# A change to a kernel

A Trainium2 kernel in raw Bass. Each change is traced through the code before it is run; then its result is given, and at the end why.

## The inputs

From the reference program:

~~~python
D_MODEL = 1024
BATCH = 1
SEQ = 1024
DEPTH = 1
DEC_BATCH = 8
DEC_SEQ = 8
PAST_LEN = 8192
PAGE_SIZE = 128
D_MIX = D_MODEL
RG_WIDTH = D_MIX // 2
RG_HEADS = 8
RG_HEAD_DIM = RG_WIDTH // RG_HEADS
CONV_WIDTH = 4
RG_C = 8.0
GLA_WIDTH = D_MIX - RG_WIDTH
GLA_HEADS = 4
GLA_DV = GLA_WIDTH // GLA_HEADS
GLA_DK = GLA_DV // 2
GLA_KEY_WIDTH = GLA_HEADS * GLA_DK
GLA_GATE_RANK = 16
GLA_GATE_NORMALIZER = 16.0
GLA_CHUNK = 32
D_FF = 2816
N_MEM = 256
XA_HEADS = 4
XA_HEAD_DIM = D_MODEL // XA_HEADS
EPS = 1e-6
OFF_RG_X = 0
OFF_RG_Y = OFF_RG_X + RG_WIDTH
OFF_Q = OFF_RG_Y + RG_WIDTH
OFF_K = OFF_Q + GLA_KEY_WIDTH
OFF_V = OFF_K + GLA_KEY_WIDTH
OFF_G = OFF_V + GLA_WIDTH
OFF_A = OFF_G + GLA_WIDTH
D_IN = OFF_A + GLA_GATE_RANK
kernel_name = "hymba_rglru_gla_macaron_memxattn_step"
~~~

The reference program's inputs, by name, type and shape:

~~~text
x_prompt: float32 [1, 1024, 1024]
x_sample: float32 [8, 8, 1024]
cache_mem_k: float32 [8, 256, 4, 256]
cache_mem_v: float32 [8, 256, 4, 256]
state_conv: float32 [8, 3, 512]
state_rglru: float32 [8, 512]
state_gla: float32 [8, 4, 64, 128]
mem_prompt: float32 [1, 256, 1024]
ffn1_norm: float32 [1024]
ffn1_w_gate: float32 [1024, 2816]
ffn1_w_up: float32 [1024, 2816]
ffn1_w_down: float32 [2816, 1024]
mix_norm: float32 [1024]
w_in: float32 [1024, 2576]
conv_w: float32 [4, 512]
conv_b: float32 [512]
rg_w_a: float32 [8, 64, 64]
rg_b_a: float32 [8, 64]
rg_w_x: float32 [8, 64, 64]
rg_b_x: float32 [8, 64]
rg_lambda: float32 [512]
rg_out_norm: float32 [512]
gla_w_a2: float32 [16, 256]
gla_b_a2: float32 [256]
gla_out_norm: float32 [128]
w_out: float32 [1024, 1024]
xattn_norm: float32 [1024]
mem_norm: float32 [1024]
w_cq: float32 [1024, 1024]
w_ck: float32 [1024, 1024]
w_cv: float32 [1024, 1024]
w_co: float32 [1024, 1024]
ffn2_norm: float32 [1024]
ffn2_w_gate: float32 [1024, 2816]
ffn2_w_up: float32 [1024, 2816]
ffn2_w_down: float32 [2816, 1024]
final_norm: float32 [1024]
~~~

## The kernel

This version passes the check below. Parts that the changes do not touch are left out, as marked.

~~~python
from contextlib import ExitStack
import concourse.bass as bass
from concourse import mybir
P = 128
D = 1024
KT = D // P
FF = 2816
FT = FF // P
SEQ, NSEQ, TS = 1024, 8, 8
SAMPLE = NSEQ * TS
TOK = SEQ + SAMPLE
MEM = 256
HEADS = 4
RANK = 16
# ... lines 15 to 17 left out
NS = [384, 384, 320]
NMAX = 384
# ... lines 20 to 35 left out
ITS = FT // 2
FFN_TILES = 6 * ITS
STAGE_TILES = {"rg": (0, 8), "gla": (8, 12), "out": (20, 8), "memk": (28, 8), "memv": (36, 8), "cq": (44, 8), "co": (52, 8)}
STAGES = [("rg", 0), ("gla", 0), ("rg", 1), ("out", 0), ("gla", 1), ("rg", 2), ("out", 1), ("gla", 2),
          ("memk", 0), ("memv", 0), ("out", 2), ("cq", 0), ("co", 0), ("cq", 1), ("co", 1), ("cq", 2), ("co", 2)]
FIRST = {}
_t = 0
for _s in STAGES:
    FIRST[_s] = _t
# ... lines 45 to 50 stand in the diff
    def __init__(self, kind, n, groups, rows, N, outs):
        self.kind, self.n, self.groups, self.rows, self.N, self.outs = kind, n, groups, rows, N, outs
        self.T = (N + P - 1) // P
NORMS = {}
AFTER_XA = [("xan", 1), ("xan", 2), ("ffn2", 0)]
def _norm(kind, n):
# ... lines 57 to 67 left out
    before = list(NORMS.values())
# ... lines 69 to 77 left out
TURN = {}
# ... lines 79 to 162 left out
def program(nc, a, out):
# ... lines 164 to 166 left out
    with ctx:
        def at(name, shape, offset, dtype=F32):
            offset = (offset + 31) // 32 * 32
            size = 4
            for s in shape[1:]:
                size *= s
            assert offset + size <= end, (name, offset + size - end)
            return nc.alloc_sbuf_tensor_at(name, shape, dtype, offset=offset), offset + size
        x, o = at("x", [P, KT, TOK], base)
        sq, o = at("sq", [P, 4, NMAX], o)
        cst, o = at("cst", [P, NC_A], o)
        vec, o = at("vec", [P, NV], o)
# ... lines 179 to 189 stand in the diff
            a_hi[n], o = at(f"a_hi{n}", [P, KT, NS[n]], o, F32R)
            a_lo[n], o = at(f"a_lo{n}", [P, KT, NS[n]], o, F32R)
        h_hi, h_lo = [None] * 2, [None] * 2
        frow, _ = at("frow", [P, 4, TOK], o)
# ... lines 194 to 197 left out
        sq_b, _ = at("sq_b", [P, 4, NMAX], o - 4 * 2 * NMAX)
# ... lines 199 to 203 left out
        S, _ = at("S", [P, 8, 2, P], hole_hi)
        qm, q = at("qm", [P, 2, KT, SAMPLE], hole_hi)
        pt0, _ = at("pt0", [P, 2 * HEADS, P], q)
        cmix, q = at("cmix", [P, NCONST - NC_A], hole_lo)
        pt1, _ = at("pt1", [P, 2 * HEADS, P], q)
# ... lines 209 to 213 left out
        pr, _ = at("pr", [P, 2, HEADS, MEM], hole_raw)
        assert q <= operands
        o = operands
        xn_hi, o = at("xn_hi", [P, KT, NMAX], o, F32R)
        xn_lo, o2 = at("xn_lo", [P, KT, NMAX], o, F32R)
# ... lines 219 to 221 left out
        s0_b, _ = at("s0_b", [P, 2, 2, P], q)
        I, _ = at("I", [P, 4, NMAX], o + 4 * 4 * NMAX)
        o = o2
        mo_lo, o2 = at("mo_lo", [P, KT, NMAX], o, F32R)
        s0_a, _ = at("s0_a", [P, NSEQ - 2, 2, P], o)
        Z, q = at("Z", [P, 2, NMAX], o)
        E_, _ = at("E_", [P, 2, NMAX], q)
        T_, _ = at("T_", [P, 4, NMAX], o + 4 * 4 * NMAX)
        osb, _ = at("osb", [P, 4, NMAX], o + 4 * 4 * NMAX)
        qa, _ = at("qa", [P, KT, NMAX], o)
# ... lines 232 to 237 left out
        memx, _ = at("memx", [P, KT, MEM], o2)
# ... lines 239 to 243 left out
        w_al_hi, o = at("w_al_hi", [P, KT, RANK], o, F32R)
# ... lines 245 to 254 left out
        R, o = at("R", [P, 4, NMAX], o)
# ... lines 256 to 266 left out
        def sem(name):
            return ctx.enter_context(nc.semaphore(name))
        raw_in = [sem(f"raw_in{k}") for k in range(6)]
        x_in = [sem(f"x_in{n}") for n in range(3)]
        const_in, mix_in, mem_in, state_in, s0_in = [sem(k) for k in ("const_in", "mix_in", "mem_in", "state_in", "s0_in")]
# ... lines 272 to 277 stand in the diff
        squared, summed, sq_used = sem("squared"), sem("summed"), sem("sq_used")
        scaled, normed = sem("scaled"), sem("normed")
        bank_full = [sem(f"bank_full{b}") for b in range(8)]
        bank_free = [sem(f"bank_free{b}") for b in range(8)]
        dve_chain, act_chain = sem("dve_chain"), sem("act_chain")
        lam_done, wal_done = sem("lam_done"), sem("wal_done")
        taps_in, taps_out = sem("taps_in"), sem("taps_out")
        conv_done, mult_ready, rg_out = sem("conv_done"), sem("mult_ready"), sem("rg_out")
        decay_done, root_mult, y_done = sem("decay_done"), sem("root_mult"), sem("y_done")
        soft_done, eneg_done, edb_done, silug_done = [sem(k) for k in ("soft_done", "eneg_done", "edb_done", "silug_done")]
        b_out, db_out, qk_out = sem("b_out"), sem("db_out"), sem("qk_out")
        max_done, pr_done, ohi_done = sem("max_done"), sem("pr_done"), sem("ohi_done")
        qm_done, ss_done, sv_done = sem("qm_done"), sem("ss_done"), sem("sv_done")
# ... lines 291 to 293 left out
        def fill_wait(eng, *key):
            b, used, _ = TURN[key]
            if used:
                eng.wait_ge(bank_free[b], used)
        def full_wait(eng, *key):
            b, _, filled = TURN[key]
# ... lines 300 to 304 left out
        def read_wait(eng, *key):
            b, used, _ = TURN[key]
# ... lines 307 to 318 left out
        GATE_UP_STEPS = 6 * ITS
        DOWNS = 3 * KT * ITS
        def wait_source(eng, kind, n):
            if kind == "ffn1":
                eng.wait_ge(x_in[n], 16)
            elif kind == "mix":
                eng.wait_ge(x_added, DOWNS - 3 * KT + KT * (n + 1))
# ... lines 326 to 335 left out
            elif kind == "ffn2":
                eng.wait_ge(evicted, FIRST["co", n] + 8)
            elif kind == "fin":
                eng.wait_ge(x_added, 2 * DOWNS - 3 * KT + KT * (n + 1))
        def squares(kind, q):
            return sq_b if kind == "fin" and q else sq
        def rows_apart(kind, n):
            return kind in ("ffn1", "fin") or kind == "ffn2" and n > 0
        @block.sync
        def _(sp):
            def load_x(n):
                sp.dma_start(x[:, :, tokens(n)], a["x"].rearrange("(k p) t -> p k t", p=P)[:, :, tokens(n)]).then_inc(x_in[n], 16)
# ... lines 348 to 368 stand in the diff
                        sp.wait_ge(ss_done, i - 2)
                    elif i - 3 == NSEQ - 1:
                        full_wait(sp, "sc", 2, 2, 1)
                    else:
# ... lines 373 to 381 stand in the diff
                    sp.dma_start(cmix[:, :], a["consts"][:, NC_A:NCONST]).then_inc(mix_in, 16)
                    sp.dma_start(bd[:, :, :], a["gates"]).then_inc(mix_in, 16)
                    sp.dma_start(w_a2[:, :], a["w_a2"]).then_inc(mix_in, 16)
# ... lines 385 to 396 stand in the diff
                    read_wait(sp, "kv", 2, 1, 3)
                    sp.dma_start(out["s_s"][:, 0:NSEQ - 2], s0_a[:, :, :, :]).then_inc(states_stored, 16)
                    sp.dma_start(out["s_s"][:, NSEQ - 2:NSEQ], s0_b[:, :, :, :]).then_inc(states_stored, 16)
                    sp.dma_start(out["s_p"], S[:, (SEQ // CH) % 8, :, :]).then_inc(states_stored, 16)
                if t == FIRST["out", 2] + 3:
                    sp.wait_ge(evicted, FIRST["memv", 0] + 8)
                    sp.dma_start(out["mem_k"], kmem[:, :, :]).then_inc(stored, 16)
                    sp.dma_start(out["mem_v"], vmem[:, :, :]).then_inc(stored, 16)
# ... lines 405 to 413 stand in the diff
                    if h == 0:
                        sp.wait_ge(normed, p.out0 + 1)
                    else:
                        read_wait(sp, "rb", "fin", n, 0)
                    sp.dma_start(out["y"].rearrange("(k p) t -> p k t", p=P)[:, 4 * h:4 * h + 4, tokens(n)], yb[:, 4 * h:4 * h + 4, tokens(n)])\
                      .then_inc(y_stored, 16)
            sp.wait_ge(y_stored, 16 * 6)
        @block.gpsimd
        def _(pool):
            def low(slot_, count):
# ... lines 424 to 434 stand in the diff
            pool.wait_ge(evicted, FIRST["rg", 2] + 4)
# ... lines 436 to 444 stand in the diff
            def link(ins):
                chain[0] += 1
                ins.then_inc(act_chain, 1)
                act.wait_ge(act_chain, chain[0])
            def prep(slot_, uses):
                act.wait_ge(raw_in[slot_], 16 * uses)
                nc.scalar.activation(w_hi_sb[:, slot_, :], raw[:, slot_, :], ACT.Copy).then_inc(w_hi, 1)
            mix_uses = MIX_TILES // RING
# ... lines 453 to 463 stand in the diff
                    if q == 0:
                        wait_source(act, kind, n)
                        before = [k for k, v in NORMS.items() if v.index == p.index - 1]
                        if before and not rows_apart(*before[0]):
                            act.wait_ge(normed, p.out0)
                    if kind == "fin":
                        act.wait_ge(sq_used, p.sq0 + q - 1)
                        act.wait_ge(hid_done, 2 * GATE_UP_STEPS)
                    elif p.sq0 + q:
                        act.wait_ge(sq_used, p.sq0 + q)
                    nc.scalar.activation(squares(kind, q)[:, :, 0:p.N], norm_source(kind, n, q), ACT.Square).then_inc(squared, 1)
            def norm_root(kind, n):
                p = NORMS[kind, n]
                act.wait_ge(sq_used, p.sq0 + p.quads)
                m = p.groups * p.T
                if p.index >= 2:
                    act.wait_ge(scaled, p.index - 1)
                ins = nc.scalar.activation(st[:, p.index % 2, 0, 0:m], bank("st", kind, n)[:, 0:m], ACT.Sqrt, bias=vec[:, V_EPS:V_EPS + 1],
                                           scale=1.0 / (P * p.rows))
                release(ins, "st", kind, n)
            def norm(kind, n):
                norm_squares(kind, n)
                norm_root(kind, n)
            def ffn(f):
                kinds = (("ffn1", "mix"), ("ffn2", "fin"))[f]
                def step(q0, s, first):
                    _, n = ffn_step(first, s)
                    act.wait_ge(gu_done, f * GATE_UP_STEPS + q0 + s + 1)
                    if f or not first or s >= 2:
                        act.wait_ge(h_done, f * GATE_UP_STEPS + q0 + s - 1)
                    N = NS[n]
                    nc.scalar.activation(sil[:, s % 2, 0:N], ps[:, 4 + 2 * (s % 2), 0:N], ACT.Silu).then_inc(silu_done, 1)
                def body(it, first, last):
                    q0 = 6 * it
                    if first:
                        if f == 0:
# ... lines 500 to 507 stand in the diff
                        norm_root(kinds[0], 1)
                    step(q0, 0, first)
# ... lines 510 to 541 stand in the diff
                    body(it, False, False)
                body(ITS - 1, False, True)
            act.wait_ge(const_in, 32)
            ffn(0)
# ... lines 546 to 557 stand in the diff
                N = NS[n]
                if j in (4, 5):
                    if j == 4:
                        act.wait_ge(wal_done, 2)
# ... lines 562 to 596 left out
            def gla_gate(n):
                N = NS[n]
                act.wait_ge(evicted, FIRST["gla", n] + 12)
# ... lines 600 to 617 left out
            def states():
                act.wait_ge(rg_out, 3)
                act.wait_ge(taps_out, 2)
                act.dma_start(memx[:, :, :], a["mem"].rearrange("(k p) t -> p k t", p=P)).then_inc(mem_in, 16)
# ... lines 622 to 624 left out
                act.dma_start(out["conv_p"], taps_p[:, :, :]).then_inc(stored, 16)
                act.dma_start(out["conv_s"], taps_s[:, :, :, :]).then_inc(stored, 16)
# ... lines 627 to 633 stand in the diff
                        rg_act(n, j)
                    if j == 4:
# ... lines 636 to 639 left out
                    if j == 8 and n < 2:
                        norm_squares("mix", n + 1, (1,))
                if n < 2:
                    norm_root("mix", n + 1)
                gla_keys(n, 0)
                if n == 2:
                    states()
# ... lines 647 to 699 stand in the diff
                act.wait_ge(max_done, i + 1)
                if i >= 2:
                    full_wait(act, "pt", (i - 2) // TT, (i - 2) % TT, 1)
                for h in range(HEADS):
                    ins = nc.scalar.activation(pr[0:w, i % 2, h, :], bank("sc", n, t, h // 2)[0:w, (h % 2) * MEM:(h % 2 + 1) * MEM], ACT.Exp,
# ... lines 705 to 714 left out
            def out_hi(n, t):
                w = P if NPROMPT[n] > t * P else SAMPLE
                if w == P:
                    for q in range(2):
                        full_wait(act, "pv", n, t, q)
                        nc.scalar.activation(mo_hi[:, 4 * q:4 * q + 4, t * P:t * P + P],
                                             bank("pv", n, t, q)[:, :].rearrange("p (a i) -> p a i", a=4), ACT.Copy).then_inc(ohi_done, 1)
                    return
                for q in range(2):
                    full_wait(act, "pv", n, t, q)
                    ins = nc.scalar.activation(pr[0:SAMPLE, (TT * n + t) % 2, 2 * q:2 * q + 2, :],
                                               bank("pv", n, t, q)[0:SAMPLE, :].rearrange("p (a i) -> p a i", a=2), ACT.Copy)
                    release(ins, "pv", n, t, q)
                full_wait(act, "ot", 2)
                nc.scalar.activation(mo_hi[:, :, t * P:t * P + w], bank("ot", 2)[:, 0:8 * w].rearrange("p (a i) -> p a i", a=8), ACT.Copy)\
# ... lines 730 to 742 stand in the diff
                softmax(n, 2)
                probs_copy(n, 1)
                out_hi(n, 0)
# ... lines 746 to 755 stand in the diff
        @block.vector
        def _(dve):
# ... lines 758 to 782 left out
            def norm_rows(kind, n, between=None):
# ... lines 784 to 787 left out
                for half in range(p.groups * p.rows // 4):
                    for r in range(4):
                        row = 4 * half + r
# ... lines 791 to 809 left out
                    src = rowbuf
# ... lines 811 to 814 left out
                    if kind == "rgo":
                        hi, lo = mo_hi[:, 0:4, 0:N], mo_lo[:, 0:4, 0:N]
                    elif kind == "glo":
                        hi, lo = mo_hi[:, 4:8, 0:N], mo_lo[:, 4:8, 0:N]
                    elif kind in ("ffn1", "ffn2"):
                        hi, lo = a_hi[n][:, rows, :], a_lo[n][:, rows, :]
                    else:
                        hi, lo = xn_hi[:, rows, 0:N], xn_lo[:, rows, 0:N]
                    link(nc.vector.tensor_copy(hi, src))
                    nc.vector.tensor_tensor(lo, src, hi.bitcast(F32), ALU.subtract).then_inc(normed, 1)
                    dve.wait_ge(normed, p.out0 + half + 1)
                    if between and half == 0:
                        between()
            def norm_wait_free(kind, n):
                if kind == "mix" and n == 0:
                    dve.wait_ge(gu_done, GATE_UP_STEPS)
                if kind == "mix" and n:
                    dve.wait_ge(tile_done, FIRST["gla", n - 1] + 12)
                if kind == "mem":
                    dve.wait_ge(tile_done, FIRST["gla", 2] + 12)
                if kind == "rgo" and n == 2:
                    dve.wait_ge(states_stored, 16 * 3)
                if kind == "xan":
                    if n == 0:
                        dve.wait_ge(tile_done, FIRST["memv", 0] + 8)
                    else:
                        dve.wait_ge(tile_done, FIRST["cq", n - 1] + 8)
                if kind == "ffn2" and n == 0:
                    dve.wait_ge(tile_done, FIRST["cq", 2] + 8)
            def norm(kind, n):
                norm_head(kind, n)
                norm_wait_free(kind, n)
                norm_rows(kind, n)
            def ffn(f):
                G, X, Q = f * GATE_UP_STEPS, f * DOWNS, 3 * KT
                kinds = (("ffn1", "mix"), ("ffn2", "fin"))[f]
                def body(it, first, last=False):
                    q0 = 6 * it
                    for s in range(6):
# ... lines 854 to 867 left out
                        dve.wait_ge(silu_done, G + q0 + s + 1)
                        if f or not first or s >= 2:
                            dve.wait_ge(hid_done, G + q0 + s - 1)
                        nc.vector.tensor_tensor(hf[:, s % 2, 0:N], sil[:, s % 2, 0:N], ps[:, b + 1, 0:N], ALU.mult).then_inc(h_done, 1)
                        if f or not first:
                            dve.wait_ge(down_done, X + Q * it - Q + KT * (n + 1))
                        dve.wait_ge(h_done, G + q0 + s + 1)
                        nc.vector.tensor_copy(h_hi[ft][:, tokens(n)], hf[:, s % 2, 0:N]).then_inc(hhi_done, 1)
                        dve.wait_ge(hhi_done, G + q0 + s + 1)
                        nc.vector.tensor_tensor(h_lo[ft][:, tokens(n)], hf[:, s % 2, 0:N], h_hi[ft][:, tokens(n)].bitcast(F32), ALU.subtract)\
                          .then_inc(hid_done, 1)
                    for n in range(3):
                        def add(m):
                            d = X + Q * it + KT * n + m
                            dve.wait_ge(down_done, d + 1)
# ... lines 883 to 897 left out
                body(0, True)
                with dve.Fori(1, ITS - 1) as it:
# ... lines 900 to 918 stand in the diff
                    if j < 4:
                        np_ = NPROMPT[n]
                        if n == 2:
                            nc.vector.tensor_copy(xs[:, j, :, 3:3 + TS], ps[:, t % RING, np_:N].rearrange("p (b t) -> p b t", t=TS))
                        ins = nc.vector.tensor_copy(xbuf[:, j, 3:3 + np_], ps[:, t % RING, 0:np_])
# ... lines 924 to 935 left out
            def evict_values(n):
                t = FIRST["gla", n]
                dve.wait_ge(tile_done, t + 4)
# ... lines 939 to 944 left out
            def rg_conv(n):
                np_, N = NPROMPT[n], NS[n]
                dve.wait_ge(evicted, FIRST["rg", n] + 4)
# ... lines 948 to 995 left out
            def low_rank(n):
                N = NS[n]
                full_wait(dve, "low", n)
                ins = nc.vector.tensor_copy(al[:, 0:N], bank("low", n)[0:RANK, 0:N])
# ... lines 1000 to 1022 left out
            def gla_scaled(n):
# ... lines 1024 to 1026 left out
                dve.wait_ge(evicted, FIRST["gla", n] + 8)
# ... lines 1028 to 1073 left out
            dve.wait_ge(down_done, DOWNS)
# ... lines 1075 to 1080 left out
            dve.wait_ge(wal_done, 1)
            nc.vector.tensor_tensor(w_al_lo[:, :, :], R[:, 0, 0:KT * RANK].rearrange("p (k r) -> p k r", k=KT),
                                    w_al_hi[:, :, :].bitcast(F32), ALU.subtract).then_inc(wal_done, 1)
# ... lines 1084 to 1092 left out
            link(nc.vector.tensor_scalar(rgc[:, 4, :], vec[:, V_LAM:V_LAM + 4], -1.0, 0.0, ALU.mult, ALU.max))
            link(nc.vector.tensor_tensor(rgc[:, 3, :], rgc[:, 3, :], rgc[:, 4, :], ALU.add))
            link(nc.vector.tensor_scalar(rgc[:, 5, :], rgc[:, 3, :], 8.0, None, ALU.mult))
# ... lines 1096 to 1103 stand in the diff
                    evict("gla", n, j)
                    if n < 2 and j in (5, 10):
                        norm_sum("mix", n + 1, j // 10)
# ... lines 1107 to 1113 left out
                if n < 2:
                    norm_wait_free("mix", n + 1)
# ... lines 1116 to 1118 left out
                    norm_rows("mix", n + 1, first_half_of_tile_1)
# ... lines 1120 to 1135 left out
                else:
# ... lines 1137 to 1140 left out
                    norm_wait_free("mem", 0)
# ... lines 1142 to 1154 left out
                    for j in range(5, 8):
                        evict("memk", 0, j)
                    norm_head("glo", n)
# ... lines 1158 to 1165 stand in the diff
                        ins.then_inc(evicted, 4)
                    norm_sum("xan", 0, 0)
                for j in range(8 if n < 2 else 4):
# ... lines 1169 to 1207 left out
            def sample_queries(lo, hi):
                if lo == 0:
                    dve.wait_ge(evicted, FIRST["cq", 2] + 8)
# ... lines 1211 to 1218 left out
            norm_wait_free("xan", 0)
# ... lines 1220 to 1222 left out
            for n in range(3):
                beside = AFTER_XA[n]
# ... lines 1225 to 1242 left out
                norm_wait_free(*beside)
# ... lines 1244 to 1248 left out
            dve.wait_ge(evicted, MIX_TILES)
# ... lines 1250 to 1255 left out
        def _(pe):
# ... lines 1257 to 1276 left out
            def norm_spread(kind, n):
                p = NORMS[kind, n]
                if kind == "mix" and n:
                    pe.wait_ge(evicted, FIRST["gla", n - 1] + 12)
# ... lines 1281 to 1289 left out
            def norm(kind, n):
                norm_stats(kind, n)
# ... lines 1292 to 1298 stand in the diff
                        ft, n = ffn_step(first, s)
                        if first and s == 0 and f == 0:
                            norm("ffn1", 0)
                        if first and s in (0, 2):
                            norm_stats(kinds[0], n + 1, (0,))
                        if first and ft == 0:
                            pe.wait_ge(normed, NORMS[kinds[0], n].out0 + 1)
                        if n == 0:
                            pe.wait_ge(w_lo, T0 + 6 * it + 2 * ft + 2)
                        if f or not first or s >= 2:
                            pe.wait_ge(h_done, G + 6 * it + s - 1)
                        for u in range(2):
                            w = 2 * ft + u
                            for k in range(KT):
                                if first and ft == 0 and u == 0 and k == 4:
                                    pe.wait_ge(normed, NORMS[kinds[0], n].out0 + 2)
                                c = slice(k * P, k * P + P)
                                ins = split_mm(ps[:, 4 + 2 * (s % 2) + u, 0:NS[n]], w_hi_sb[:, w, c], w_lo_sb[:, w, c],
                                               a_hi[n][:, k, :], a_lo[n][:, k, :], k == 0, k == KT - 1)
                            if u:
                                ins.then_inc(gu_done, 1)
                            if first and s in (0, 2) and u == 0:
                                norm_stats(kinds[0], n + 1, (1,))
                            if first and s in (0, 2) and u:
                                norm_spread(kinds[0], n + 1)
                    pe.wait_ge(w_lo, T0 + 6 * it + 6)
                    for n in range(3):
                        pe.wait_ge(hid_done, G + 6 * it + (2 * n + 2 if first else 3 + n + 1))
                        for m in range(KT):
                            if last and n == 1 and m == 4:
                                pe.wait_ge(h_done, G + GATE_UP_STEPS)
                                norm_stats(kinds[1], 0, (0,))
                            if last and n == 2 and m == 4:
                                norm_spread(kinds[1], 0)
                            if f or not first or KT * n + m >= 4:
                                pe.wait_ge(x_added, X + Q * it + KT * n + m - 3)
                            c = slice(m * P, m * P + P)
                            for ft in range(2):
                                ins = split_mm(ps[:, m % 4, 0:NS[n]], w_hi_sb[:, 4 + ft, c], w_lo_sb[:, 4 + ft, c],
                                               h_hi[ft][:, tokens(n)], h_lo[ft][:, tokens(n)], ft == 0, ft == 1)
                            ins.then_inc(down_done, 1)
                        if last and n == 1:
                            norm_stats(kinds[1], 0, (1,))
                body(0, True)
# ... lines 1343 to 1350 stand in the diff
                    if norm_of and k in (0, 4):
                        pe.wait_ge(normed, NORMS[norm_of].out0 + k // 4 + 1)
                    c = slice(k * P, k * P + P)
                    ins = split_mm(ps[:, k4, 0:N], w_hi_sb[:, k4, c], w_lo_sb[:, k4, c], hi[:, k, 0:N], lo[:, k, 0:N],
                                   k == 0, k == KT - 1)
                ins.then_inc(tile_done, 1)
# ... lines 1357 to 1371 stand in the diff
                        for i in range((N + P - 1) // P):
                            r = slice(i * P, min(N, i * P + P))
                            w = r.stop - r.start
                            nc.tensor.matmul(ps[0:w, i, :], hi[:, k, r], w_hi_sb[:, k4, c], start=(k == 0), stop=False)
                            nc.tensor.matmul(ps[0:w, i, :], lo[:, k, r], w_hi_sb[:, k4, c], start=False, stop=False)
                            ins = nc.tensor.matmul(ps[0:w, i, :], hi[:, k, r], w_lo_sb[:, k4, c], start=False, stop=(k == KT - 1))
                    ins.then_inc(tile_done, 1)
# ... lines 1379 to 1384 left out
            def low_rank(n):
                N = NS[n]
                if n == 0:
                    pe.wait_ge(wal_done, 2)
                fill_wait(pe, "low", n)
# ... lines 1390 to 1393 left out
            def decay_logits(n):
                N = NS[n]
                read_wait(pe, "low", n)
# ... lines 1397 to 1414 left out
                        ins = nc.tensor.matmul(bank("at", n, t, e)[0:w, p * w:p * w + w], qk[rows, 2 + p, cols], qk[rows, p, cols],
                                               start=True, stop=True)
# ... lines 1417 to 1431 left out
            def gla_b(n, t):
# ... lines 1433 to 1448 left out
                for p in range(2):
                    for at_, width, state in parts:
                        last = p == 1 and at_ + width == w
# ... lines 1452 to 1471 left out
            pe.wait_ge(x_added, DOWNS)
            tiles(FIRST["rg", 0], 2, xn_hi, xn_lo, NS[0], ("mix", 0))
            for n in range(3):
                low_rank(n)
                token_tiles(FIRST["gla", n], xn_hi, xn_lo, NS[n])
                decay_logits(n)
                gates(n)
                tiles(FIRST["gla", n] + 4, 1, xn_hi, xn_lo, NS[n])
                if n < 2:
                    norm_stats("mix", n + 1, (0,))
                tiles(FIRST["gla", n] + 8, 1, xn_hi, xn_lo, NS[n])
                if n < 2:
                    norm_stats("mix", n + 1, (1,))
                    norm_spread("mix", n + 1)
                gla_a(n, 0)
                gla_a(n, 1)
                if n == 2:
                    pe.wait_ge(evicted, FIRST["gla", 2] + 12)
                    norm_stats("mem", 0, (0,))
# ... lines 1491 to 1497 stand in the diff
                    norm_stats("rgo", n)
                    gla_b(n, 1)
# ... lines 1500 to 1509 left out
                else:
                    norm_stats("mem", 0, (1,))
                    gla_a(n, 2)
# ... lines 1513 to 1519 stand in the diff
                    gla_sample_kv(0, 4)
                    memk_tile(2)
# ... lines 1522 to 1542 left out
            def scores(n, t):
                i = TT * n + t
                if t == 0:
                    pe.wait_ge(evicted, FIRST["cq", n] + 8)
# ... lines 1547 to 1623 left out
            for n in range(3):
                beside = AFTER_XA[n]
                tiles(FIRST["cq", n], 1, xn_hi, xn_lo, NS[n], ("xan", n))
                norm_stats(*beside, (0,))
                tiles(FIRST["cq", n] + 4, 1, xn_hi, xn_lo, NS[n])
# ... lines 1629 to 1650 left out
                    tiles(FIRST["co", n], 2, mo_hi, mo_lo, NS[n])
                else:
                    tiles(FIRST["co", n], 2, mo_hi, mo_lo, NS[n])
# ... lines 1654 to 1659 left out
def kernel(**inputs):
# ... lines 1661 to 1673 left out
    rg, q, k, v, g, low = np.split(w_in, [1024, 1280, 1536, 2048, 2560], axis=1)
    mix_tiles = np.concatenate([tiles(rg), wide(v), tiles(q), tiles(k), tiles(g), tiles(i["w_out"]), tiles(i["w_ck"]), wide(i["w_cv"]),
# ... lines 1676 to 1733 left out
~~~

## The check

Each version is built for the chip and then run in the instruction-level simulator with its race detector on. The run must end, and the outputs must be finite and agree with the reference within bounds. A version can fail by a data race, a semaphore race, a deadlock, NaN or inf, wrong values, a read of memory that it has not written, or a refusal by the build. The simulator fills memory that was never written with NaN and refuses most reads of bytes that still belong to an earlier tile.

## Change 1, to the kernel above

~~~diff
--- before.py
+++ after.py
@@ -45,6 +45,9 @@
     _t += STAGE_TILES[_s[0]][1]
 MIX_TILES = _t
 RING = 4
+ROWS = sum(v[1] for v in STAGE_TILES.values())
+STAGED = ROWS // (ITS - 1)
+assert STAGED * (ITS - 1) == ROWS and STAGED == 6
 def ffn_step(first, s):
     return (s % 2, s // 2) if first else (s // 3, s % 3)
 class Norm:
@@ -179,11 +182,14 @@
         rgc, o = at("rgc", [P, 8, 4], o)
         st, o = at("st", [P, 2, 2, 12], o)
         o = (o + 63) // 64 * 64
-        w_hi_sb, o = at("w_hi_sb", [P, 6, 1024], o, F32R)
-        ffn_lo = o
-        w_lo_sb, o = at("w_lo_sb", [P, 6, 1024], o, F32R)
-        raw, o = at("raw", [P, 6, 1024], o)
-        operands = o
+        w_sb, ffn_end = at("w_sb", [P, 2, 6, 1024], o, F32R)
+        w_raw, _ = at("w_raw", [P, 2, 6, 1024], o)
+        w_hi_sb, w_lo_sb, raw = w_sb[:, 0], w_sb[:, 1], w_raw[:, 1]
+        ffn_lo = o + 6 * 4096
+        st_w, _ = at("st_w", [P, 3, 2, 1024], ffn_end, F32R)
+        st_raw, operands = at("st_raw", [P, 3, 2, 1024], ffn_end)
+        o = operands
+        split = nc.dram_tensor("split", [ROWS, P, 2, 1024], F32, kind="Internal").ap()
         yb, _ = at("yb", [P, KT, TOK], operands)
         a_hi, a_lo = [None] * 3, [None] * 3
         for n in range(3):
@@ -272,6 +278,8 @@
         kc_in = [sem(f"kc_in{k}") for k in range(3)]
         stored, states_stored, y_stored = sem("stored"), sem("states_stored"), sem("y_stored")
         w_hi, w_lo = sem("w_hi"), sem("w_lo")
+        stage_in, stage_out = [sem(f"stage_in{k}") for k in range(3)], [sem(f"stage_out{k}") for k in range(3)]
+        stage_hi, stage_lo = sem("stage_hi"), sem("stage_lo")
         gu_done, silu_done, h_done, hhi_done, hid_done = [sem(k) for k in ("gu_done", "silu_done", "h_done", "hhi_done", "hid_done")]
         down_done, x_added = sem("down_done"), sem("x_added")
         tile_done, evicted = sem("tile_done"), sem("evicted")
@@ -348,21 +356,54 @@
             load_x(0)
             sp.dma_start(cst[:, :], a["consts"][:, 0:NC_A]).then_inc(const_in, 16)
             sp.dma_start(vec[:, 0:NV], a["vectors"]).then_inc(const_in, 16)
-            def ffn_loads(f, it, first):
+            def ffn_load(f, it, k):
                 src = [a[f"ffn{f + 1}_{w}"] for w in ("gate", "up", "gate", "up", "down", "down")]
+                half = (0, 0, 1, 1, 0, 1)[k]
+                sp.dma_start(raw[:, k, :], src[k][bass.ds(2 * it + half, 1), :, :].rearrange("a p n -> p (a n)")).then_inc(raw_in[k], 16)
+            def stage_load(it, j):
+                if not (isinstance(it, int) and it == 0 and j < 3):
+                    sp.wait_ge(stage_out[j % 3], 16 * (2 * it + j // 3))
+                sp.dma_start(st_raw[:, j % 3, 1, :], a["mix_tiles"][bass.ds(STAGED * it + j, 1), :, :].rearrange("a p n -> p (a n)"))\
+                  .then_inc(stage_in[j % 3], 16)
+            def stage_store(it, j):
+                sp.wait_ge(stage_lo, STAGED * it + j + 1)
+                sp.dma_start(split[bass.ds(STAGED * it + j, 1), :, :, :].rearrange("a p h n -> p (a h) n"), st_w[:, j % 3, :, :].bitcast(F32))\
+                  .then_inc(stage_out[j % 3], 16)
+            def ffn_loads(f):
+                G, X = f * GATE_UP_STEPS, f * DOWNS
                 for k in range(6):
-                    if not first:
-                        sp.wait_ge(w_lo, f * (FFN_TILES + MIX_TILES) + 6 * it + k - 5)
-                    elif f and k < RING:
-                        sp.wait_ge(w_lo, FFN_TILES + MIX_TILES - RING + k + 1)
+                    if f and k < RING:
+                        sp.wait_ge(tile_done, MIX_TILES - RING + k + 1)
                     elif f and k == RING:
                         sp.wait_ge(evicted, MIX_TILES)
                         sp.wait_ge(stored, 16 * 5)
                     elif k in (2, 4):
                         load_x(k // 2)
-                    half = (0, 0, 1, 1, 0, 1)[k]
-                    sp.dma_start(raw[:, k, :], src[k][bass.ds(2 * it + half, 1), :, :].rearrange("a p n -> p (a n)"))\
-                      .then_inc(raw_in[k], 16)
+                    ffn_load(f, 0, k)
+                def body(it, first):
+                    if f == 0:
+                        for j in range(3):
+                            stage_load(it, j)
+                    sp.wait_ge(gu_done, G + 6 * it + (5 if first else 3))
+                    ffn_load(f, it + 1, 0)
+                    ffn_load(f, it + 1, 1)
+                    if f == 0:
+                        for j in range(3):
+                            stage_store(it, j)
+                        for j in range(3, 6):
+                            stage_load(it, j)
+                    sp.wait_ge(gu_done, G + 6 * it + 6)
+                    ffn_load(f, it + 1, 2)
+                    ffn_load(f, it + 1, 3)
+                    if f == 0:
+                        for j in range(3, 6):
+                            stage_store(it, j)
+                    sp.wait_ge(down_done, X + 3 * KT * (it + 1))
+                    ffn_load(f, it + 1, 4)
+                    ffn_load(f, it + 1, 5)
+                body(0, True)
+                with sp.Fori(1, ITS - 1) as it:
+                    body(it, False)
             def cache_loads():
                 for i in range(3, 2 * NSEQ):
                     if i - 3 < NSEQ - 1:
@@ -373,9 +414,9 @@
                         sp.wait_ge(sv_done, i - 2 - NSEQ)
                     src = a["cache_k"][i, :, :] if i < NSEQ else a["cache_v"][i - NSEQ, :, :]
                     sp.dma_start(kc[:, i % 3, :], src).then_inc(kc_in[i % 3], 16)
-            ffn_loads(0, 0, True)
-            with sp.Fori(1, ITS) as it:
-                ffn_loads(0, it, False)
+            ffn_loads(0)
+            for k in range(3):
+                sp.wait_ge(stage_out[k], 16 * 2 * (ITS - 1))
             for t in range(MIX_TILES):
                 if t == 4:
                     sp.wait_ge(down_done, DOWNS)
@@ -385,12 +426,15 @@
                     sp.dma_start(h0[:, :, :], a["h0"]).then_inc(mix_in, 16)
                     sp.dma_start(R[:, 0, 0:KT * RANK], a["w_alow"]).then_inc(mix_in, 16)
                     sp.dma_start(taps_s[:, :, :, :], a["conv0"]).then_inc(state_in, 16)
-                if t == FIRST["co", 2] + 6:
+                if t == FIRST["co", 2] + 4:
                     cache_loads()
                 stage = max((s for s in STAGES if FIRST[s] <= t), key=lambda s: FIRST[s])
                 row = STAGE_TILES[stage[0]][0] + t - FIRST[stage]
-                sp.wait_ge(w_lo, FFN_TILES + t - RING + 1 if t >= RING else FFN_TILES - 6 + t + 1)
-                sp.dma_start(raw[:, t % RING, :], a["mix_tiles"][row, :, :]).then_inc(raw_in[t % RING], 16)
+                if t < RING:
+                    sp.wait_ge(gu_done, GATE_UP_STEPS)
+                else:
+                    sp.wait_ge(tile_done, t - RING + 1)
+                sp.dma_start(w_sb[:, :, t % RING, :].bitcast(F32), split[row, :, :, :]).then_inc(raw_in[t % RING], 16)
                 if t == FIRST["memk", 0] + 7:
                     for b in range(NSEQ):
                         read_wait(sp, "kvs", b)
@@ -405,9 +449,7 @@
                 if t == FIRST["cq", 2]:
                     for i in range(3):
                         sp.dma_start(kc[:, i, :], a["cache_k"][i, :, :]).then_inc(kc_in[i], 16)
-            ffn_loads(1, 0, True)
-            with sp.Fori(1, ITS) as it:
-                ffn_loads(1, it, False)
+            ffn_loads(1)
             for n in range(3):
                 p = NORMS["fin", n]
                 for h in range(2):
@@ -424,11 +466,28 @@
                 pool.wait_ge(w_hi, count)
                 nc.gpsimd.tensor_tensor(w_lo_sb[:, slot_, :], raw[:, slot_, :], w_hi_sb[:, slot_, :].bitcast(F32), ALU.subtract)\
                   .then_inc(w_lo, 1)
-            with pool.Fori(0, ITS) as it:
-                for k in range(6):
-                    low(k, 6 * it + k + 1)
-            for k in range(3):
-                low(k, FFN_TILES + k + 1)
+            def stage_low(it, j):
+                pool.wait_ge(stage_hi, STAGED * it + j + 1)
+                nc.gpsimd.tensor_tensor(st_w[:, j % 3, 1, :], st_raw[:, j % 3, 1, :], st_w[:, j % 3, 0, :].bitcast(F32), ALU.subtract)\
+                  .then_inc(stage_lo, 1)
+            def ffn(f):
+                before = f * FFN_TILES
+                for k in range(4):
+                    low(k, before + k + 1)
+                with pool.Fori(0, ITS - 1) as it:
+                    low(4, before + 6 * it + 5)
+                    low(5, before + 6 * it + 6)
+                    if f == 0:
+                        for j in range(3):
+                            stage_low(it, j)
+                    for k in range(4):
+                        low(k, before + 6 * it + 7 + k)
+                    if f == 0:
+                        for j in range(3, 6):
+                            stage_low(it, j)
+                low(4, before + 6 * ITS - 1)
+                low(5, before + 6 * ITS)
+            ffn(0)
             pool.wait_ge(state_in, 16)
             nc.gpsimd.tensor_copy(xs[:, :, :, 0:3], taps_s[:, :, :, :]).then_inc(taps_in, 1)
             pool.wait_ge(taps_in, 1)
@@ -436,9 +495,7 @@
             nc.gpsimd.tensor_copy(taps_s[:, :, :, :], xs[:, :, :, TS:TS + 3]).then_inc(taps_out, 1)
             nc.gpsimd.tensor_copy(taps_p[:, :, :], xbuf[:, :, NPROMPT[2]:NPROMPT[2] + 3]).then_inc(taps_out, 1)
             pool.wait_ge(w_lo, FFN_TILES + MIX_TILES)
-            with pool.Fori(0, ITS) as it:
-                for k in range(6):
-                    low(k, FFN_TILES + MIX_TILES + 6 * it + k + 1)
+            ffn(1)
         @block.scalar
         def _(act):
             chain = [0]
@@ -453,11 +510,9 @@
             def ffn_prep(f, it, k):
                 before = f * (ITS + (mix_uses if k < RING else 0))
                 prep(k, before + it + 1)
-            def mix_prep(t):
-                if t < MIX_TILES:
-                    if t >= RING:
-                        act.wait_ge(tile_done, t - RING + 1)
-                    prep(t % RING, ITS + t // RING + 1)
+            def stage_prep(it, j):
+                act.wait_ge(stage_in[j % 3], 16 * (2 * it + j // 3 + 1))
+                nc.scalar.activation(st_w[:, j % 3, 0, :], st_raw[:, j % 3, 1, :], ACT.Copy).then_inc(stage_hi, 1)
             def norm_squares(kind, n, quads=(0, 1)):
                 p = NORMS[kind, n]
                 for q in quads[:p.quads]:
@@ -500,8 +555,6 @@
                             norm("ffn1", 0)
                             norm_squares("ffn1", 1, (0,))
                         for k in range(4):
-                            if f:
-                                act.wait_ge(tile_done, MIX_TILES - RING + k + 1)
                             ffn_prep(f, 0, k)
                             if k == (3 if f else 1):
                                 norm_squares(kinds[0], 1, (1,))
@@ -510,32 +563,30 @@
                     if first:
                         norm_squares(kinds[0], 2, (0,))
                     for k in (4, 5):
-                        if not first:
-                            act.wait_ge(down_done, f * DOWNS + 3 * KT * it)
                         ffn_prep(f, it, k)
                         if first and k == 5:
                             norm_squares(kinds[0], 2, (1,))
                             norm_root(kinds[0], 2)
                         step(q0, k - 3, first)
+                    if f == 0 and not last:
+                        for j in range(3):
+                            stage_prep(it, j)
                     step(q0, 3, first)
                     if not (first or last):
-                        act.wait_ge(gu_done, f * GATE_UP_STEPS + q0 + 3)
                         ffn_prep(f, it + 1, 0)
                     step(q0, 4, first)
                     if not last:
                         if first:
-                            act.wait_ge(gu_done, f * GATE_UP_STEPS + q0 + 5)
                             ffn_prep(f, it + 1, 0)
                         ffn_prep(f, it + 1, 1)
                     step(q0, 5, first)
                     if not last:
-                        act.wait_ge(gu_done, f * GATE_UP_STEPS + q0 + 6)
                         ffn_prep(f, it + 1, 2)
                         ffn_prep(f, it + 1, 3)
+                        if f == 0:
+                            for j in range(3, 6):
+                                stage_prep(it, j)
                     else:
-                        if f == 0:
-                            for t in range(3):
-                                mix_prep(t)
                         norm(kinds[1], 0)
                 body(0, True, False)
                 with act.Fori(1, ITS - 1) as it:
@@ -546,12 +597,8 @@
             lam = vec[:, V_LAM:V_LAM + 4]
             link(nc.scalar.activation(rgc[:, 0, :], lam, ACT.Abs))
             nc.scalar.activation(rgc[:, 1, :], rgc[:, 0, :], ACT.Exp, scale=-1.0).then_inc(lam_done, 1)
-            for t in range(8):
-                mix_prep(FIRST["rg", 0] + t + 3)
-                if t == 4:
-                    act.wait_ge(mix_in, 16 * 5)
-                    nc.scalar.activation(w_al_hi[:, :, :], R[:, 0, 0:KT * RANK].rearrange("p (k r) -> p k r", k=KT), ACT.Copy)\
-                      .then_inc(wal_done, 1)
+            act.wait_ge(mix_in, 16 * 5)
+            nc.scalar.activation(w_al_hi[:, :, :], R[:, 0, 0:KT * RANK].rearrange("p (k r) -> p k r", k=KT), ACT.Copy).then_inc(wal_done, 1)
             act.wait_ge(lam_done, 2)
             nc.scalar.activation(rgc[:, 3, :], rgc[:, 2, :], ACT.Ln).then_inc(lam_done, 1)
             def rg_act(n, j):
@@ -627,7 +674,6 @@
                 act.dma_start(out["h"], hlast[:, :, :]).then_inc(stored, 16)
             for n in range(3):
                 for j in range(12):
-                    mix_prep(FIRST["gla", n] + j + 3)
                     if j == 3 and n < 2:
                         norm_squares("mix", n + 1, (0,))
                     if j != 5:
@@ -647,53 +693,27 @@
                 gla_keys(n, 1)
                 gla_gate(n)
                 if n < 2:
-                    tile = FIRST["rg", n + 1] + 3
-                    mix_prep(tile)
                     gla_outs(n, 0)
                     norm_squares("rgo", n)
-                    mix_prep(tile + 1)
                     gla_keys(n, 2)
-                    mix_prep(tile + 2)
                     gla_outs(n, 1)
                     norm_root("rgo", n)
-                    mix_prep(tile + 3)
                     gla_outs(n, 2)
-                    mix_prep(tile + 4)
                     norm_squares("glo", n)
-                    mix_prep(tile + 5)
                     norm_root("glo", n)
-                    mix_prep(tile + 6)
-                    mix_prep(tile + 7)
                 else:
-                    tile = FIRST["memk", 0] + 3
-                    mix_prep(tile)
                     norm_squares("mem", 0, (0,))
                     gla_outs(n, 0)
                     norm_squares("mem", 0, (1,))
                     gla_keys(n, 2)
                     norm_root("mem", 0)
                     gla_outs(n, 1)
-                    mix_prep(tile + 1)
                     gla_outs(n, 2)
-                    mix_prep(tile + 2)
-                    mix_prep(tile + 3)
                     norm_squares("rgo", n)
-                    mix_prep(tile + 4)
                     norm_root("rgo", n)
-                    mix_prep(tile + 5)
-                    mix_prep(tile + 6)
                     norm_squares("glo", n)
-                    mix_prep(tile + 7)
                     norm_root("glo", n)
-                    for j in range(8, 16):
-                        mix_prep(tile + j)
-                    norm_squares("xan", 0, (0,))
-                for j in range(8):
-                    mix_prep(FIRST["out", n] + j + 3)
-                    if n == 2 and j == 1:
-                        norm_squares("xan", 0, (1,))
-                    if n == 2 and j == 4:
-                        norm_root("xan", 0)
+                    norm("xan", 0)
             def softmax(n, t):
                 w = P if NPROMPT[n] > t * P else SAMPLE
                 i = TT * n + t
@@ -730,13 +750,7 @@
                   .then_inc(ohi_done, 1)
             for n in range(3):
                 beside = AFTER_XA[n]
-                for j in range(8):
-                    mix_prep(FIRST["cq", n] + j + 3)
-                    if j == 1:
-                        norm_squares(*beside, (0,))
-                    if j == 5:
-                        norm_squares(*beside, (1,))
-                norm_root(*beside)
+                norm(*beside)
                 softmax(n, 0)
                 softmax(n, 1)
                 probs_copy(n, 0)
@@ -746,10 +760,7 @@
                 probs_copy(n, 2)
                 out_hi(n, 1)
                 out_hi(n, 2)
-                for j in range(8):
-                    mix_prep(FIRST["co", n] + j + 3)
-                    if n == 2 and j == 3:
-                        norm_squares("ffn2", 1, (0,))
+            norm_squares("ffn2", 1, (0,))
             ffn(1)
             norm("fin", 1)
             norm("fin", 2)
@@ -900,19 +911,9 @@
                     body(it, False)
                 body(ITS - 1, False, True)
             ffn(0)
-            def mix_low(t):
-                if t >= MIX_TILES:
-                    return
-                k = t % RING
-                dve.wait_ge(w_hi, FFN_TILES + t + 1)
-                if t == 3:
-                    dve.wait_ge(w_lo, FFN_TILES + 3)
-                nc.vector.tensor_tensor(w_lo_sb[:, k, :], raw[:, k, :], w_hi_sb[:, k, :].bitcast(F32), ALU.subtract).then_inc(w_lo, 1)
             def evict(kind, n, j):
                 t = FIRST[kind, n] + j
                 N = NS[n]
-                if not (kind == "gla" and j < 4):
-                    mix_low(t + 3)
                 dve.wait_ge(tile_done, t + 1)
                 src = ps[:, t % RING, 0:N]
                 if kind == "rg":
@@ -1096,8 +1097,6 @@
             nc.vector.tensor_scalar(rgc[:, 6, :], rgc[:, 3, :], -8.0, None, ALU.mult).then_inc(lam_done, 1)
             for n in range(3):
                 low_rank(n)
-                for j in range(3, 7):
-                    mix_low(FIRST["gla", n] + j)
                 evict_values(n)
                 z_vec(n)
                 for j in range(4, 12):
@@ -1158,8 +1157,6 @@
                     norm_rows("glo", n)
                     for half in range(2):
                         t = FIRST["memv", 0] + 4 * half
-                        for j in range(3, 7):
-                            mix_low(t + j)
                         dve.wait_ge(tile_done, t + 4)
                         for i in range(2):
                             ins = nc.vector.tensor_copy(vmem[:, i, 512 * half:512 * half + 512], ps[:, i, :])
@@ -1292,7 +1289,7 @@
                 norm_spread(kind, n)
             def ffn(f):
                 kinds = (("ffn1", "mix"), ("ffn2", "fin"))[f]
-                T0 = f * (FFN_TILES + MIX_TILES)
+                T0 = f * FFN_TILES
                 G, X, Q = f * GATE_UP_STEPS, f * DOWNS, 3 * KT
                 def body(it, first, last=False):
                     for s in range(6):
@@ -1343,8 +1340,10 @@
                 with pe.Fori(1, ITS - 1) as it:
                     body(it, False)
                 body(ITS - 1, False, True)
-            def tile(t, k4, hi, lo, N, norm_of=None):
-                pe.wait_ge(w_lo, t + FFN_TILES + 1)
+            def weights_wait(k4, group):
+                pe.wait_ge(raw_in[k4], 16 * (ITS + group + 1))
+            def tile(t, k4, group, hi, lo, N, norm_of=None):
+                weights_wait(k4, group)
                 if not (isinstance(t, int) and t < 4):
                     pe.wait_ge(evicted, t - 3)
                 for k in range(KT):
@@ -1357,15 +1356,15 @@
             def tiles(first, groups, hi, lo, N, norm_of=None):
                 if first < 4 or groups == 1:
                     for t in range(first, first + RING * groups):
-                        tile(t, t % RING, hi, lo, N, norm_of if t == first else None)
+                        tile(t, t % RING, t // RING, hi, lo, N, norm_of if t == first else None)
                 else:
                     with pe.Fori(0, groups) as g:
                         for k4 in range(RING):
-                            tile(first + RING * g + k4, k4, hi, lo, N)
+                            tile(first + RING * g + k4, k4, first // RING + g, hi, lo, N)
             def token_tiles(first, hi, lo, N):
                 pe.wait_ge(evicted, first)
                 for k4 in range(4):
-                    pe.wait_ge(w_lo, FFN_TILES + first + k4 + 1)
+                    weights_wait(k4, first // RING)
                     for kk in range(2):
                         k = 2 * k4 + kk
                         c = slice(kk * 512, kk * 512 + 512)
@@ -1491,7 +1490,7 @@
                 gla_b(n, 0)
                 if n < 2:
                     def rg_tile(j):
-                        tile(FIRST["rg", n + 1] + j, j % RING, xn_hi, xn_lo, NS[n + 1], None if j else ("mix", n + 1))
+                        tile(FIRST["rg", n + 1] + j, j % RING, (FIRST["rg", n + 1] + j) // RING, xn_hi, xn_lo, NS[n + 1], None if j else ("mix", n + 1))
                     rg_tile(0)
                     gla_a(n, 2)
                     rg_tile(1)
@@ -1513,7 +1512,7 @@
                     norm_spread("mem", 0)
                     gla_b(n, 1)
                     def memk_tile(j):
-                        tile(FIRST["memk", 0] + j, j % RING, xn_hi, xn_lo, MEM, None if j else ("mem", 0))
+                        tile(FIRST["memk", 0] + j, j % RING, (FIRST["memk", 0] + j) // RING, xn_hi, xn_lo, MEM, None if j else ("mem", 0))
                     memk_tile(0)
                     gla_b(n, 2)
                     memk_tile(1)
~~~

### Trace

1. The hunks in the diff's order.
   - Constants: `ROWS`, `STAGED` and an assert.
   - SBUF: `w_sb`, `w_raw` and views `w_hi_sb`, `w_lo_sb`, `raw`; `st_w`, `st_raw`; DRAM `split`.
   - Semaphores: `stage_in`, `stage_out`, `stage_hi`, `stage_lo`.
   - SP: new `ffn_load`, `stage_load`, `stage_store`, `ffn_loads`; mix tiles now come from `split`; `cache_loads` moves to +4.
   - Pool: `stage_low`, `ffn(f)`, and the tail calls `ffn(1)`.
   - ACT: `mix_prep` goes, `stage_prep` comes; several norm calls move.
   - DVE: `mix_low` and its calls go.
   - PE: `T0` becomes `f * FFN_TILES`; mix tiles wait on `raw_in` through `weights_wait`.

2. Constants. FT = 22, ITS = 11, FFN_TILES = 66. ROWS = 8 + 12 + 5·8 = 60, and 60 // 10 = 6, so the assert holds. MIX_TILES = 24 + 36 + 24 + 8 + 8 + 24 + 24 = 148, which is 37 uses per ring slot.

3. Space. `w_sb` takes 2·6·4096 = 49152 bytes and `st_w` 3·2·4096 = 24576. The old three buffers took 3·24576 = 73728, the same sum, so `operands` does not move. `ffn_lo = o + 6 * 4096` is still the start of the low half, whose view is `w_sb[:, 1]`.

4. Does the aliasing of `raw` and `w_lo_sb` lose data? Both name the second half of the same bytes. ACT reads raw and increments `w_hi`. Pool's `low` waits `pool.wait_ge(w_hi, count)`, then subtracts with its output on its own first input, at equal elements. The high part is already taken, and PE waits on `w_lo`. The next DMA into that half must wait for PE: trip 0 waits for gu_done 5, and with `ffn_step` giving ft = s % 2 the ft = 0 steps are s = 0, 2, 4, so 5 covers slots 0 and 1. A middle trip, it = 5, waits 30 + 3, and s = 0 to 2 are its ft = 0 steps. Slots 2 and 3 wait for 6it + 6, and slots 4 and 5 for down_done 24(it + 1). The buffer is safe, and ACT's overwrite of the high half inherits the order through `raw_in`.

5. Counts in the first FFN. Pool's prologue passes `w_hi` 1 to 4; trip 0 passes 5, 6, then 7 to 10; trip 9 passes 59, 60, then 61 to 64; the tail passes 65 and 66. ACT prepares in the same order: 0 to 3, then 4, 5, then 0, 1, 2, 3 of the next trip. The stage order also agrees: three after slots 4 and 5, three after slots 2 and 3. `w_lo` ends at exactly 66.

6. Can the staging deadlock or race? Trip 0 loads j = 0 to 2 freely. j = 3 waits stage_out[0] ≥ 16, given by the store of j = 0. Trip 1, j = 0 waits 32, after the store of j = 3. Trip 9, j = 5 waits 16·19 on slot 2. ACT waits 16·(2it + j//3 + 1). Each slot has one DMA in flight on its own semaphore, which meets the Trainium skill's DMA page on two DMAs sharing one semaphore. `stage_store` waits `stage_lo`, which follows `stage_hi`. SP blocks on `stage_lo` only after issuing loads 0 and 1 of the next trip, so Pool and ACT have what they need. This part closes.

7. Reads of `split`. SP waits `stage_out[k]` ≥ 320 for all three slots, 20 stores each, before any mix tile. All 60 rows are then in DRAM. The Trainium skill says the full increment means the data has landed.

8. Mix ring. Tiles t < 4 wait gu_done 66, when slots 0 to 3 are no longer read. Later tiles wait `tile_done` t − 3. PE waits `raw_in[k4]` ≥ 16·(11 + group + 1): tile 0 needs 192, tile 147 (group 36) needs 768. SP supplies 11 + 37 = 48 increments per slot, so these waits are met. ACT's `before` of ITS + 37 for f = 1 matches for k < 4.

9. Who now raises `w_lo` during the mix phase? Earlier, Pool's three `low(k, FFN_TILES + k + 1)` and DVE's `mix_low` for t = 3 to 147 supplied 3 + 145 = 148. Both are removed. The old total 66 + 148 = 214 was accounted for wholly by them, so no unseen increment is needed to make up the old count. The remaining incrementer shown is `low`, called only inside Pool's `ffn(0)` and `ffn(1)`.

10. Does any wait still expect the old total? In the Pool hunk a context line survives: `pool.wait_ge(w_lo, FFN_TILES + MIX_TILES)`, directly before the added `ffn(1)`. It asks for w_lo ≥ 66 + 148 = 214. From step 5, w_lo stands at 66 when Pool arrives. The only instructions that could raise it further are in `ffn(1)`, behind this wait on the same queue. Pool can never move past it.

11. What follows on the other engines? SP loads slots 0 to 3 of the second FFN and ACT prepares them. PE's first step there waits `pe.wait_ge(w_lo, T0 + 2)` = 68 with T0 = 66, which needs Pool's first `low` of `ffn(1)`. PE stops, so gu_done of the second FFN does not rise. SP then stops at `gu_done` 66 + 5 and ACT at its first `step`. SP's final `y_stored` wait is never met. The hang holds on every schedule.

12. Could something fail sooner? The removed `mix_low` and `mix_prep` took `w_hi`, `w_lo` and `tile_done` waits from DVE and ACT with them. `evict` keeps `dve.wait_ge(tile_done, t + 1)`, and `norm_squares` keeps its `sq_used` and `wait_source` waits. Several consumers in the mix phase lie in lines left out, so an ordering that leaned on those waits cannot be excluded, but nothing printed shows one. The moved `norm` calls keep the order in which ACT takes the norms.

13. Forecast: the staging, aliasing and ring counts hold, and a race in unseen mix lines is only possible. The certain fault is Pool's wait for `w_lo` ≥ 214 when only 66 can arrive. The run should stop at the start of the second FFN in a deadlock.

Verdict before the run: it deadlocks (chance of passing: 3 in 100).

### Result

The version deadlocked.

~~~text
DeadlockException: Deadlock detected!
simulate(): machine quiescent with 5 timeline(s) still parked — deadlock:
  Core 0: PL waits for an instruction of its own.
  The program has branches, so an instruction said to be still to come may never run.
  Core 0: PL is stuck at I-788 (EventSemaphore, just before kernel.py:467): w_lo (Sem121) is 66 and must be >= 214. PL I-789 (TensorTensor, kernel.py:467) would add 1, but comes 1 instruction after this wait, on the same engine; 11 more instructions would add to it.
  Core 0: PE is stuck at I-10379 (EventSemaphore, just before kernel.py:1255): w_lo (Sem121) is 66 and must be >= 68. PL I-789 (TensorTensor, kernel.py:467) would add 1, but comes 1 instruction after I-788, where PL is stuck; 11 more instructions would add to it.
  Core 0: DVE is stuck at I-3537 (EventSemaphore, just before kernel.py:781): bank_free0 (Sem152) is 7 and must be >= 8. ACT I-1506 (Activation, kernel.py:536) would add 1, but comes 2 instructions after I-1505, where ACT is stuck.
  Core 0: ACT is stuck at I-1505 (EventSemaphore, just before kernel.py:536): sq_used (Sem141) is 29 and must be >= 30. PE I-10408 (Matmult, kernel.py:1271) would add 1, but comes 27 instructions after I-10379, where PE is stuck; 8 more instructions would add to it.
  Core 0: SP is stuck at I-653 (DMACopy, kernel.py:362): gu_done (Sem130) is 66 and must be >= 71. PE I-10432 (Matmult, kernel.py:1257) would add 1, but comes 51 instructions after I-10379, where PE is stuck; 17 more instructions would add to it.
~~~

## Trying a fix

Step 10 found it: PL's I-788 is the kept `pool.wait_ge(w_lo, FFN_TILES + MIX_TILES)`, 66 against 214, with I-789 behind it. PE's 68 is step 11's. `low` already waits for `w_hi`, so the obsolete wait only needs to go.

~~~diff
--- before.py
+++ after.py
@@ -495,5 +495,4 @@
             nc.gpsimd.tensor_copy(taps_s[:, :, :, :], xs[:, :, :, TS:TS + 3]).then_inc(taps_out, 1)
             nc.gpsimd.tensor_copy(taps_p[:, :, :], xbuf[:, :, NPROMPT[2]:NPROMPT[2] + 3]).then_inc(taps_out, 1)
-            pool.wait_ge(w_lo, FFN_TILES + MIX_TILES)
             ffn(1)
         @block.scalar
~~~

Pool enters `ffn(1)` and waits for `w_hi` 67, which follows ACT's `prep`, the slot's `raw_in` and SP's `tile_done` wait, so the ring slot is free. Only Pool now raises `w_lo`; it gives PE's 68 and ends at 132. The `raw_in` counts also match. The remaining risk is a race or a wrong count in the second FFN, which the hang hid; its loop repeats the first one's pattern, so it should pass. Chance of passing: 91 in 100.

The patched version passed the check.

The run confirms that the second FFN completes and gives right values once Pool enters `ffn(1)`; it was not made on a chip. The patch cures the fault: the deleted wait could never be met, and `low` keeps its own wait for `w_hi`. It gives up no overlap and no part of the change. No other printed wait still expects the old total, since `T0` is already `f * FFN_TILES`. No hunk was tested alone.

## Why change 1 failed

The rule that decides the case comes from the code and the message: an engine cannot pass a wait that only its own later instructions can satisfy. Before the change Pool's three extra `low` calls and DVE's `mix_low` made the total reachable, and the wait kept Pool's second round behind DVE's share. A chip would hang too; the Trainium skill's page on debugging hangs lists unsatisfiable semaphore waits as a cause.

The trace in hindsight. The forecast was right. Steps 9 and 10 decided it, and the message bears out both the count reached and the count asked for.

One step is false in its words. Step 11 says "ACT at its first `step`"; the message has ACT parked on `sq_used`, 29 against 30. The activation behind that wait would raise `bank_free0`, as the `release` in `norm_root` does, so it is the Sqrt of a norm, which comes before any `step` of the second FFN. The cause is unchanged.

Step 12 rested on left-out lines; the race doubt there did not show before the stop, and the patched version, which keeps the same staging, settles it for the simulator.

To carry over. When a change moves or deletes the instructions that raise a semaphore, recount every remaining wait on that semaphore, including unchanged context lines, and check that no wait needs an increment that only later instructions of its own queue can give.
